# A change to a kernel

A Trainium2 kernel in Tile. Each change is traced through the code before it is run; then its result is given, and at the end why.

## The inputs

From the reference program:

~~~python
D_MODEL = 2048
BATCH = 1
SEQ = 1024
DEPTH = 1
N_MIXERS = 4
MIX_WIDTH = D_MODEL
RMS_EPS = 1e-6
NEG_INF = -1e30
S5_GROUP = 16
S5_GROUPS = MIX_WIDTH // S5_GROUP
S5_STATE = 64
S5_DT_MIN = 1e-3
S5_DT_MAX = 1e-1
DIFF_HEADS = 16
DIFF_HEAD_DIM = MIX_WIDTH // (2 * DIFF_HEADS)
Q_BLOCK = 128
MOBA_HEADS = 16
MOBA_HEAD_DIM = MIX_WIDTH // MOBA_HEADS
MOBA_BLOCK = 256
MOBA_TOPK = 3
MOBA_Q_CHUNK = 16
SWA_Q_HEADS = 32
SWA_KV_HEADS = 4
SWA_HEAD_DIM = MIX_WIDTH // SWA_Q_HEADS
SWA_WINDOW = 128
kernel_name = 'hybrid_s5_diff_moba_swa_trunk'
_drawn_inputs = setup_inputs
def setup_inputs(seed: int = 0) -> dict:
    key = jax.random.key(seed)
    ks = jax.random.split(key, 32)
    f32 = jnp.float32
    d, e = D_MODEL, MIX_WIDTH
    n_a, n_b, n_c, n_d = (_n_layers_of(0), _n_layers_of(1), _n_layers_of(2), _n_layers_of(3))
    g, p, c = S5_GROUPS, S5_STATE, S5_GROUP
    def nrm(k, shape, scale):
        return jax.random.normal(k, shape, f32) * scale
    swa_cols = SWA_Q_HEADS * SWA_HEAD_DIM + 2 * SWA_KV_HEADS * SWA_HEAD_DIM + e
    n_idx = jnp.arange(p, dtype=f32)
    return {
        'x': nrm(ks[0], (BATCH, SEQ, d), 1.0),
        'pre_norm': 1.0 + nrm(ks[1], (DEPTH, d), 0.02),
        'post_norm': 1.0 + nrm(ks[2], (DEPTH, d), 0.02),
        's5_w_in': nrm(ks[3], (n_a, d, 2 * e), d ** -0.5),
        's5_a_re': -0.5 + nrm(ks[4], (n_a, g, p), 0.01),
        's5_a_im': math.pi * n_idx + nrm(ks[5], (n_a, g, p), 0.01),
        's5_log_dt': jax.random.uniform(ks[6], (n_a, g), f32, math.log(S5_DT_MIN), math.log(S5_DT_MAX)),
        's5_b_re': nrm(ks[7], (n_a, g, p, c), (2 * c) ** -0.5),
        's5_b_im': nrm(ks[8], (n_a, g, p, c), (2 * c) ** -0.5),
        's5_c_re': nrm(ks[9], (n_a, g, c, p), 0.5),
        's5_c_im': nrm(ks[10], (n_a, g, c, p), 0.5),
        's5_d': nrm(ks[11], (n_a, e), 1.0),
        's5_w_glu': nrm(ks[12], (n_a, e, e), e ** -0.5),
        's5_b_glu': nrm(ks[13], (n_a, e), 0.01),
        's5_w_out': nrm(ks[14], (n_a, e, d), e ** -0.5),
        'diff_w_in': nrm(ks[15], (n_b, d, 4 * e), d ** -0.5),
        'diff_lq1': nrm(ks[16], (n_b, DIFF_HEAD_DIM), 0.1),
        'diff_lk1': nrm(ks[17], (n_b, DIFF_HEAD_DIM), 0.1),
        'diff_lq2': nrm(ks[18], (n_b, DIFF_HEAD_DIM), 0.1),
        'diff_lk2': nrm(ks[19], (n_b, DIFF_HEAD_DIM), 0.1),
        'diff_subln': 1.0 + nrm(ks[20], (n_b, 2 * DIFF_HEAD_DIM), 0.02),
        'diff_w_out': nrm(ks[21], (n_b, e, d), e ** -0.5),
        'moba_w_in': nrm(ks[22], (n_c, d, 4 * e), d ** -0.5),
        'moba_w_out': nrm(ks[23], (n_c, e, d), e ** -0.5),
        'swa_w_in': nrm(ks[24], (n_d, d, swa_cols), d ** -0.5),
        'swa_sinks': nrm(ks[25], (n_d, SWA_Q_HEADS), 0.5),
        'swa_w_out': nrm(ks[26], (n_d, e, d), e ** -0.5),
    }
def setup_inputs(seed=0):
    import zlib
    import numpy as np
    out = dict(_drawn_inputs(seed))
    spreads = {}
    factors = {'post_norm': 3.904, 's5_a_re': 8.0, 's5_b_glu': 8.0}
    for name, (base, spread) in spreads.items():
        noise = np.random.default_rng([zlib.crc32(name.encode()), seed]).standard_normal(out[name].shape)
        drawn = base * np.exp(spread * noise) if base else spread * noise
        out[name] = jnp.asarray(drawn.astype(out[name].dtype))
    for name, factor in factors.items():
        out[name] = (out[name] * factor).astype(out[name].dtype)
    return out
~~~

## The kernel

This version passes the check below.

~~~python
import math
from collections import deque
from contextlib import ExitStack
import concourse.bass as bass
import concourse.tile as tile
from concourse import mybir
from concourse._compat import with_exitstack
F32 = mybir.dt.float32
F32R = mybir.dt.float32r
I32 = mybir.dt.int32
AF = mybir.ActivationFunctionType
OP = mybir.AluOpType
AX = mybir.AxisListType
EPS = 1e-6
NS = 8
NK = 128
GC = 16
NP = 64
MAGIC = 1.5 * 2.0 ** 23
def _poly(op, v, out, z, coefs):
    op(v.tensor_scalar, out, z, coefs[0], coefs[1], op0=OP.mult, op1=OP.add)
    for c in coefs[2:]:
        op(v.tensor_tensor, out, out, z, op=OP.mult)
        op(v.tensor_scalar, out, out, c, None, op0=OP.add)
def _exp(op, v, pool, out, x, shape):
    xc = pool.tile(shape, F32, name="ex_x")
    n = pool.tile(shape, F32, name="ex_n")
    r = pool.tile(shape, F32, name="ex_r")
    p = pool.tile(shape, F32, name="ex_p")
    e = pool.tile(shape, I32, name="ex_e")
    op(v.tensor_scalar, xc, x, -87.0, 88.0, op0=OP.max, op1=OP.min)
    op(v.tensor_scalar, n, xc, 1.44269504088896341, MAGIC, op0=OP.mult, op1=OP.add)
    op(v.tensor_scalar, n, n, -MAGIC, None, op0=OP.add)
    op(v.scalar_tensor_tensor, r, n, -0.693359375, xc, op0=OP.mult, op1=OP.add)
    op(v.scalar_tensor_tensor, r, n, 2.12194440e-4, r, op0=OP.mult, op1=OP.add)
    _poly(op, v, p, r, [1.9875691500e-4, 1.3981999507e-3, 8.3334519073e-3, 4.1665795894e-2,
                        1.6666665459e-1, 5.0000001201e-1])
    op(v.tensor_tensor, p, p, r, op=OP.mult)
    op(v.tensor_tensor, p, p, r, op=OP.mult)
    op(v.tensor_tensor, p, p, r, op=OP.add)
    op(v.tensor_scalar, p, p, 1.0, None, op0=OP.add)
    op(v.tensor_scalar, e, n, 127.0, 2.0 ** 23, op0=OP.add, op1=OP.mult)
    op(v.tensor_tensor, out, p, e.bitcast(F32), op=OP.mult)
def _rsqrt(nc, pool, dst, var, tag, n=1):
    v = nc.vector
    r = pool.tile([128, n], F32, name=tag + "_r")
    t = pool.tile([128, n], F32, name=tag + "_t")
    nc.scalar.activation(r, var, AF.Sqrt)
    v.reciprocal(r, r)
    v.tensor_tensor(t, r, r, op=OP.mult)
    v.tensor_tensor(t, t, var, op=OP.mult)
    v.tensor_scalar(t, t, -0.5, 1.5, op0=OP.mult, op1=OP.add)
    v.tensor_tensor(dst, r, t, op=OP.mult)
@with_exitstack
def s5_trunk_kernel(ctx: ExitStack, tc: tile.TileContext, x, pre_norm, post_norm, w_in, a_re, a_im,
                    log_dt, b_re, b_im, c_re, c_im, d_skip, w_glu, b_glu, w_out, out):
    nc = tc.nc
    v, act, pe = nc.vector, nc.scalar, nc.tensor
    D = x.shape[2]
    KT = D // 128
    G = D // GC
    HB = G // 4
    E2 = 2 * D
    x, out = x[0], out[0]
    w_in, w_glu, w_out = w_in[0], w_glu[0], w_out[0]
    consts = ctx.enter_context(tc.tile_pool(name="consts", bufs=1))
    actp = ctx.enter_context(tc.tile_pool(name="acts", bufs=4 * KT))
    wp = ctx.enter_context(tc.tile_pool(name="weights", bufs=3))
    ev = ctx.enter_context(tc.tile_pool(name="evac", bufs=3))
    ps = ctx.enter_context(tc.tile_pool(name="psum", bufs=4, space=bass.MemoryType.PSUM))
    dram = ctx.enter_context(tc.tile_pool(name="scratch", bufs=1, space=bass.MemoryType.DRAM))
    ctx.enter_context(tc.manual_schedule())
    def bank(tag):
        return ps.tile([128, 512], F32, tag=tag, name="ps_" + tag)
    pieces = []
    units = [(0, (0,)), (1, (0,)), (0, (1,)), (1, (1,))] + [(t, (0, 1)) for t in range(2, 2 * KT)]
    for t, _ in units:
        for k0 in range(0, KT, 4):
            pieces.append(("in", t, k0))
    for half in range(2):
        for n in range(D // 512):
            for kt in range(KT):
                pieces.append(("glu", n, kt))
        for n in range(D // 512):
            for kt in range(KT):
                pieces.append(("out", n, kt))
    last = len(pieces) - KT
    raw_t, hi_t, lo_t = {}, {}, {}
    def rows_cg(w, kt, c0):
        n = w.shape[1]
        return bass.AP(tensor=w.tensor, offset=w.offset + kt * 128 * n + c0,
                       ap=[[n, GC], [GC * n, 8], [1, 512]])
    def load_piece(i, ahead=False):
        if i >= len(pieces) or i >= last and not ahead:
            return
        kind, a, b = pieces[i]
        r = wp.tile([128, 512], F32, name="w_raw") if i < last else ev.tile([128, 512], F32, name="ev")
        raw_t[i] = r
        if kind == "in":
            src = w_in[b * 128:(b + 4) * 128, a * 128:(a + 1) * 128].rearrange("(k p) n -> p k n", p=128)
            nc.sync.dma_start(r.rearrange("p (k n) -> p k n", k=4), src)
        else:
            nc.sync.dma_start(r, rows_cg(w_glu if kind == "glu" else w_out, b, a * 512))
    def split_piece(i):
        if i >= len(pieces) or i not in raw_t:
            return
        r = raw_t.pop(i)
        if i >= last:
            h, l = actp.tile([128, 512], F32R, name="act"), actp.tile([128, 512], F32R, name="act")
        else:
            h, l = wp.tile([128, 512], F32R, name="w_hi"), wp.tile([128, 512], F32R, name="w_lo")
        if pieces[i][0] == "out":
            rv, hv, lv = r, h, l
        else:
            rv = r.rearrange("p (j g c) -> p j c g", j=4, c=GC)
            hv = h.rearrange("p (j c g) -> p j c g", j=4, c=GC)
            lv = l.rearrange("p (j c g) -> p j c g", j=4, c=GC)
        act.activation(hv, rv, AF.Copy)
        v.tensor_tensor(lv, rv, hv.bitcast(F32), op=OP.subtract)
        hi_t[i], lo_t[i] = h, l
    ident = consts.tile([128, 128], F32)
    kio = consts.tile([128, 128], F32)
    cmask = consts.tile([128, GC], F32)
    sgn = consts.tile([128, 1], F32)
    hpi = consts.tile([128, 1], F32)
    nc.gpsimd.iota(kio, pattern=[[1, 128]], base=0, channel_multiplier=-1,
                   allow_small_or_imprecise_dtypes=True)
    v.tensor_scalar(ident, kio, 0.0, None, op0=OP.is_equal)
    nc.gpsimd.iota(kio, pattern=[[1, 128]], base=0, channel_multiplier=0,
                   allow_small_or_imprecise_dtypes=True)
    v.tensor_tensor(cmask, ident[:, 0:16], ident[:, 32:48], op=OP.add)
    v.tensor_tensor(cmask, cmask, ident[:, 64:80], op=OP.add)
    v.tensor_tensor(cmask, cmask, ident[:, 96:112], op=OP.add)
    v.memset(sgn[0:64], 1.0)
    v.memset(sgn[64:128], -1.0)
    v.memset(hpi, math.pi / 2)
    gain = consts.tile([128, KT], F32)
    bhalf = consts.tile([128, KT], F32)
    dcol = consts.tile([128, HB], F32)
    tab2 = consts.tile([128, 3, G // 2], F32)
    tab_d = dram.tile([128, HB, 264], F32, name="tab_d")
    pw_d = dram.tile([8, G, 2, NP], F32, name="pw_d")
    bb_d = dram.tile([GC, G, 2, NP], F32, name="bb_d")
    u_d = [dram.tile([NS, GC, 8, NK], F32, name=f"u_d{t}") for t in range(KT)]
    g_d = [dram.tile([NS, GC, 8, NK], F32, name=f"g_d{t}") for t in range(KT)]
    z_d = [dram.tile([2, 128, 512], F32, name=f"z_d{t}") for t in range(KT)]
    NHP = 3
    hp_d = [dram.tile([128, 2, 128], F32, name=f"hp_d{i}") for i in range(NHP)]
    xk = x.rearrange("(k s) d -> s k d", s=NS)
    NQ = KT // 4
    p0 = ExitStack()
    keep = p0.enter_context(tc.tile_pool(name="keep", bufs=1))
    p0s = ExitStack()
    sm = p0s.enter_context(tc.tile_pool(name="small", bufs=1))
    ldt = sm.tile([G, 1], F32, name="ldt")
    lr = sm.tile([G, NP], F32, name="lr")
    li = sm.tile([G, NP], F32, name="li")
    gtmp = sm.tile([2 * KT, 128], F32, name="gtmp")
    dtmp = sm.tile([HB, 4, 32], F32, name="dtmp")
    rstd = sm.tile([128, NS], F32, name="rstd")
    var = sm.tile([128, NS], F32, name="var")
    ssq = sm.tile([128, NS, NQ], F32, name="ssq")
    act.activation(rstd[:, 0:1], hpi, AF.Sqrt)
    nc.gpsimd.dma_start(gtmp[:KT], pre_norm[0].rearrange("(k p) -> k p", p=128))
    nc.gpsimd.dma_start(gtmp[KT:], b_glu[0].rearrange("(k p) -> k p", p=128))
    v.memset(dtmp, 0.0)
    nc.gpsimd.dma_start(dtmp[:, :, :GC], d_skip[0].rearrange("(h j c) -> h j c", j=4, c=GC))
    hT = {}
    dg = {}
    xa = {}
    for s in range(4):
        for c in range(NQ):
            t = actp.tile([128, 512], F32, name="act")
            nc.sync.dma_start(t, xk[s][:, c * 512:(c + 1) * 512])
            xa[s, c] = t
    load_piece(0)
    for t, src in ((ldt, log_dt.rearrange("a g -> g a")), (lr, a_re[0]), (li, a_im[0])):
        nc.sync.dma_start(t, src)
    load_piece(1)
    load_piece(2)
    for half in range(2):
        for kt in range(KT):
            hT[kt, half] = (actp.tile([128, 512], F32R, name="act"), actp.tile([128, 512], F32R, name="act"))
    p0x = ExitStack()
    xp = p0x.enter_context(tc.tile_pool(name="xload", bufs=4))
    def load_x(s):
        t = xp.tile([128, D], F32, name="x_t")
        nc.sync.dma_start(t, xk[s])
        for c in range(NQ):
            xa[s, c] = t[:, c * 512:(c + 1) * 512]
    sqa = ev.tile([128, 512], F32, name="ev_t", bufs=2)
    sqv = ev.tile([128, 512], F32, name="ev")
    def sq_x(s, c):
        if c % 2 == 0:
            act.activation(sqa, xa[s, c], AF.Square, accum_out=ssq[:, s, c:c + 1])
        else:
            v.scalar_tensor_tensor(sqv, xa[s, c], 1.0, xa[s, c], op0=OP.mult, op1=OP.mult,
                                   accum_out=ssq[:, s, c:c + 1])
    def rstd_x(s0, n):
        c = slice(s0, s0 + n)
        v.tensor_reduce(var[:, c], ssq[:, c], axis=AX.X, op=OP.add)
        v.tensor_scalar(var[:, c], var[:, c], 1.0 / D, EPS, op0=OP.mult, op1=OP.add)
        _rsqrt(nc, sm, rstd[:, c], var[:, c], "xr%d" % n, n)
        for s in range(s0, s0 + n):
            dg[s] = xp.tile([128, 128], F32, name="dg%d" % (s % 4), bufs=1)
            v.tensor_scalar(dg[s], ident, rstd[:, s:s + 1], None, op0=OP.mult)
    def trans_x(half, kt, bk=None, js=(0, 1, 2, 3)):
        if kt >= KT:
            return
        pb = bank("s") if bk is None else bk
        c, o = divmod(kt * 128, 512)
        for j in js:
            pe.matmul(pb[:, j * 128:(j + 1) * 128], lhsT=xa[4 * half + j, c][:, o:o + 128], rhs=dg[4 * half + j],
                      start=True, stop=True)
        if js[-1] < 3:
            return pb
        h, l = hT[kt, half]
        act.activation(h, pb, AF.Copy, scale=gain[:, kt:kt + 1])
        v.scalar_tensor_tensor(l, pb, gain[:, kt:kt + 1], h.bitcast(F32), op0=OP.mult, op1=OP.subtract)
    ops = deque()
    def fill(n):
        for _ in range(n):
            if ops:
                ops.popleft()()
    def chain(lst):
        def op(f, *a, **k):
            lst.append(lambda: f(*a, **k))
        return op
    def small(name):
        return sm.tile([G, NP], F32, name=name)
    def merge(a, b):
        while a or b:
            for q in (a, b):
                if q:
                    ops.append(q.popleft())
    op = chain(ops)
    dt = sm.tile([G, 1], F32, name="dt")
    _exp(op, v, sm, dt, ldt, [G, 1])
    mag, th, lrdt = small("mag"), small("th"), small("lrdt")
    op(v.tensor_scalar, th, li, dt, None, op0=OP.mult)
    op(v.tensor_scalar, lrdt, lr, dt, None, op0=OP.mult)
    qa, qb = deque(), deque()
    _exp(chain(qa), v, sm, mag, lrdt, [G, NP])
    op = chain(qb)
    n_, r_, z_ = small("n_"), small("r_"), small("z_")
    op(v.tensor_scalar, n_, th, 2.0 / math.pi, MAGIC, op0=OP.mult, op1=OP.add)
    op(v.tensor_scalar, n_, n_, -MAGIC, None, op0=OP.add)
    op(v.scalar_tensor_tensor, r_, n_, -1.5703125, th, op0=OP.mult, op1=OP.add)
    op(v.scalar_tensor_tensor, r_, n_, -4.837512969970703125e-4, r_, op0=OP.mult, op1=OP.add)
    op(v.scalar_tensor_tensor, r_, n_, -7.54978995489188e-8, r_, op0=OP.mult, op1=OP.add)
    op(v.tensor_tensor, z_, r_, r_, op=OP.mult)
    sn, cs = small("sn"), keep.tile([G, NP], F32, name="cs")
    _poly(op, v, sn, z_, [-1.9515295891e-4, 8.3321608736e-3, -1.6666654611e-1])
    op(v.tensor_tensor, sn, sn, z_, op=OP.mult)
    op(v.tensor_tensor, sn, sn, r_, op=OP.mult)
    op(v.tensor_tensor, sn, sn, r_, op=OP.add)
    merge(qa, qb)
    op = chain(qa)
    _poly(op, v, cs, z_, [2.443315711809948e-5, -1.388731625493765e-3, 4.166664568298827e-2])
    op(v.tensor_tensor, cs, cs, z_, op=OP.mult)
    op(v.tensor_scalar, cs, cs, -0.5, None, op0=OP.add)
    op(v.tensor_tensor, cs, cs, z_, op=OP.mult)
    op(v.tensor_scalar, cs, cs, 1.0, None, op0=OP.add)
    op = chain(qb)
    m_, am, cq, sq_ = small("m_"), small("am"), small("cq"), keep.tile([G, NP], F32, name="sq_")
    op(v.tensor_scalar, m_, n_, 0.25, MAGIC, op0=OP.mult, op1=OP.add)
    op(v.tensor_scalar, m_, m_, -MAGIC, None, op0=OP.add)
    op(v.scalar_tensor_tensor, m_, m_, -4.0, n_, op0=OP.mult, op1=OP.add)
    op(v.tensor_scalar, am, m_, -1.0, None, op0=OP.mult)
    op(v.tensor_tensor, am, am, m_, op=OP.max)
    op(v.tensor_scalar, cq, am, -1.0, 1.0, op0=OP.mult, op1=OP.add)
    op(v.tensor_scalar, sq_, am, -1.0, 2.0, op0=OP.mult, op1=OP.add)
    op(v.tensor_tensor, sq_, sq_, m_, op=OP.mult)
    merge(qa, qb)
    pw = keep.tile([G, 9, 2, NP], F32, name="pw")
    pr, pi = pw[:, :, 0], pw[:, :, 1]
    ta = sm.tile([G, 4, NP], F32, name="ta")
    tb = sm.tile([G, 4, NP], F32, name="tb")
    ab_r, ab_i = pr[:, 1], pi[:, 1]
    op = chain(ops)
    op(v.tensor_tensor, ta[:, 0], cs, cq, op=OP.mult)
    op(v.tensor_tensor, tb[:, 0], sn, sq_, op=OP.mult)
    op(v.tensor_tensor, ta[:, 1], sn, cq, op=OP.mult)
    op(v.tensor_tensor, tb[:, 1], cs, sq_, op=OP.mult)
    op(v.tensor_tensor, ta[:, 0], ta[:, 0], tb[:, 0], op=OP.subtract)
    op(v.tensor_tensor, ta[:, 1], ta[:, 1], tb[:, 1], op=OP.add)
    op(v.tensor_tensor, ab_r, ta[:, 0], mag, op=OP.mult)
    op(v.tensor_tensor, ab_i, ta[:, 1], mag, op=OP.mult)
    op = chain(qa)
    den, fr, fi, am1, t3, t4 = z_, sq_, cs, cq, lrdt, th
    op(v.tensor_tensor, den, lr, lr, op=OP.mult)
    op(v.tensor_tensor, t4, li, li, op=OP.mult)
    op(v.tensor_scalar, am1, ab_r, -1.0, None, op0=OP.add)
    op(v.tensor_tensor, den, den, t4, op=OP.add)
    op(v.tensor_tensor, t3, am1, lr, op=OP.mult)
    op(v.tensor_tensor, t4, ab_i, li, op=OP.mult)
    op(v.reciprocal, den, den)
    op(v.tensor_tensor, t3, t3, t4, op=OP.add)
    op(v.tensor_tensor, t4, am1, li, op=OP.mult)
    op(v.tensor_tensor, fr, t3, den, op=OP.mult)
    op(v.tensor_tensor, t3, ab_i, lr, op=OP.mult)
    op(v.tensor_tensor, t3, t3, t4, op=OP.subtract)
    op(v.tensor_tensor, fi, t3, den, op=OP.mult)
    ch = keep.tile([G, 3, NP], F32, name="ch")
    tau = sn
    op(v.tensor_tensor, am, mag, mag, op=OP.mult)
    op(v.tensor_scalar, tau, r_, 4.0 / math.pi, None, op0=OP.mult)
    op(v.tensor_tensor, am, am, am, op=OP.mult)
    op(v.tensor_scalar, m_, tau, MAGIC, -MAGIC, op0=OP.add, op1=OP.add)
    op(v.tensor_tensor, ch[:, 0], am, am, op=OP.mult)
    op(v.tensor_tensor, tau, tau, m_, op=OP.subtract)
    op(v.tensor_scalar, ch[:, 1], tau, 96.0, -96.0, op0=OP.add, op1=OP.add)
    op(v.tensor_tensor, ch[:, 2], tau, ch[:, 1], op=OP.subtract)
    op = chain(qb)
    op(v.memset, pr[:, 0], 1.0)
    op(v.memset, pi[:, 0], 0.0)
    for lo_, n in ((1, 1), (2, 2), (4, 4)):
        sa = slice(1, 1 + n)
        so = slice(1 + lo_, 1 + lo_ + n)
        br = pr[:, lo_:lo_ + 1].to_broadcast([G, n, NP])
        bi = pi[:, lo_:lo_ + 1].to_broadcast([G, n, NP])
        op(v.tensor_tensor, ta[:, :n], pr[:, sa], br, op=OP.mult)
        op(v.tensor_tensor, tb[:, :n], pi[:, sa], bi, op=OP.mult)
        op(v.tensor_tensor, pr[:, so], ta[:, :n], tb[:, :n], op=OP.subtract)
        op(v.tensor_tensor, ta[:, :n], pr[:, sa], bi, op=OP.mult)
        op(v.tensor_tensor, tb[:, :n], pi[:, sa], br, op=OP.mult)
        op(v.tensor_tensor, pi[:, so], ta[:, :n], tb[:, :n], op=OP.add)
    merge(qb, qa)
    def vec_gain():
        pb = bank("s")
        pe.transpose(pb[:, :2 * KT], gtmp, ident[:2 * KT, :2 * KT])
        v.tensor_copy(gain, pb[:, :KT])
    def vec_rest():
        bperm = sm.tile([2 * KT, 128], F32, name="bperm")
        v.tensor_copy(bperm.rearrange("k (c g) -> k c g", c=GC), gtmp.rearrange("k (g c) -> k c g", c=GC))
        pb = bank("s")
        pe.transpose(pb[:, :2 * KT], bperm, ident[:2 * KT, :2 * KT])
        v.tensor_scalar(bhalf, pb[:, KT:2 * KT], 0.5, None, op0=OP.mult)
        pb = bank("s")
        pe.transpose(pb[:, :HB], dtmp.rearrange("h j c -> h (j c)"), ident[:HB, :HB])
        v.tensor_copy(dcol, pb[:, :HB])
    x_done = []
    def prep():
        while ops:
            fill(3)
            yield
        while not x_done:
            yield
        vec_rest()
        p0x.close()
        p0s.close()
        p1 = ExitStack()
        big = p1.enter_context(tc.tile_pool(name="prep", bufs=1))
        craw = big.tile([G, GC, 2, NP], F32, name="tabA")
        brw = big.tile([G, 2, NP, GC], F32, name="tabB")
        nc.gpsimd.dma_start(craw[:, :, 0], c_re[0])
        nc.gpsimd.dma_start(craw[:, :, 1], c_im[0])
        nc.gpsimd.dma_start(brw[:, 0], b_re[0])
        nc.gpsimd.dma_start(brw[:, 1], b_im[0])
        nc.gpsimd.dma_start(pw_d.rearrange("t g f p -> g t (f p)"), pw[:, :8].rearrange("g t f p -> g t (f p)"))
        yield
        pb = bank("s")
        for i in range(3):
            pe.transpose(pb[:NP, i * G:(i + 1) * G], ch[:, i], ident[:G, :G])
        pv = pb[:NP, :3 * G].rearrange("p (i q a) -> p i q a", i=3, a=2)
        v.tensor_copy(tab2[:NP], pv[:, :, :, 0])
        v.tensor_copy(tab2[NP:], pv[:, :, :, 1])
        yield
        pst = big.tile([128, HB, 2, 4, 9], F32, name="st3")
        for f, p in enumerate((pr, pi)):
            po = pst[:, :, f].rearrange("p h g t -> p t h g")
            for t0 in range(0, 9, 4):
                nt = min(4, 9 - t0)
                pb = bank("s")
                for j in range(nt):
                    pe.transpose(pb[:NP, j * G:(j + 1) * G], p[:, t0 + j], ident[:G, :G])
                pv = pb[:NP, :nt * G].rearrange("p (t h g) -> p t h g", t=nt, g=4)
                act.activation(po[:NP, t0:t0 + nt], pv, AF.Copy)
                v.tensor_copy(po[NP:, t0:t0 + nt], pv)
                yield
        nc.gpsimd.dma_start(tab_d[:, :, 192:264], pst.rearrange("p h f g t -> p h (f g t)"))
        def transposed(src, st, scale):
            o = st.rearrange("p h g c -> p c h g")
            for c0 in range(0, GC, 4):
                pb = bank("s")
                for j in range(4):
                    pe.transpose(pb[:, j * G:(j + 1) * G], src(c0 + j), ident[:G, :G])
                pv = pb[:, :4 * G].rearrange("p (c h g) -> p c h g", c=4, g=4)
                act.activation(o[:, c0:c0 + 4], pv, AF.Copy, scale=scale)
                yield pv, slice(c0, c0 + 4)
        st = big.tile([128, HB, 2, 4, GC], F32, name="st12")
        o2 = st[:, :, 1].rearrange("p h g c -> p c h g")
        for pv, c in transposed(lambda c: craw[:, c].rearrange("g a p -> g (a p)"), st[:, :, 0], sgn):
            v.tensor_scalar(o2[0:64, c], pv[64:128], -1.0, None, op0=OP.mult)
            v.tensor_scalar(o2[64:128, c], pv[0:64], -1.0, None, op0=OP.mult)
            yield
        nc.gpsimd.dma_start(tab_d[:, :, 0:128], st.rearrange("p h f g c -> p h (f g c)"))
        bb = big.tile([G, GC, 2, NP], F32, name="tabA")
        bsw = brw.rearrange("g a p c -> g a c p")
        frb = fr[:, None, :].to_broadcast([G, 8, NP])
        fib = fi[:, None, :].to_broadcast([G, 8, NP])
        for c0 in (0, 8):
            sl = slice(c0, c0 + 8)
            for o, a, b, op in ((0, 0, 1, OP.subtract), (1, 1, 0, OP.add)):
                t1 = ev.tile([128, 512], F32, name="ev_t", bufs=2).rearrange("g (c p) -> g c p", c=8)[:G]
                t2 = ev.tile([128, 512], F32, name="ev").rearrange("g (c p) -> g c p", c=8)[:G]
                v.tensor_tensor(t1, bsw[:, a, sl], frb, op=OP.mult)
                v.tensor_tensor(t2, bsw[:, b, sl], fib, op=OP.mult)
                yield
                v.tensor_tensor(bb[:, sl, o], t1, t2, op=op)
                yield
        nc.gpsimd.dma_start(bb_d.rearrange("c g f p -> g c (f p)"), bb.rearrange("g c a p -> g c (a p)"))
        st = big.tile([128, HB, 4, GC], F32, name="st3")
        yield
        yield
        for _ in transposed(lambda c: bb[:, c].rearrange("g a p -> g (a p)"), st, 1.0):
            yield
        nc.gpsimd.dma_start(tab_d[:, :, 128:192], st.rearrange("p h g c -> p h (g c)"))
        zpad = ev.tile([128, 128], F32, name="ev_t", bufs=2)
        v.memset(zpad, 0.0)
        for i in range(NHP):
            nc.gpsimd.dma_start(hp_d[i][:, 0], zpad)
        p1.close()
        p0.close()
        yield
    s5s = ExitStack()
    s5 = None
    S_b = []
    def s5_begin():
        nonlocal s5
        s5 = s5s.enter_context(tc.tile_pool(name="s5", bufs=1))
        t = s5.tile([128, 4, NK], F32, name="S")
        v.memset(t, 0.0)
        S_b.append(t)
    C0 = math.sqrt(2.0 / math.pi)
    rot = [128, 2, 2, NK]
    def s5_steps(h):
        st = {}
        blk, o = divmod(h, 2)
        def tab():
            st["t"] = s5.tile([128, 264], F32, name="tab", bufs=2)
            nc.sync.dma_start(st["t"], tab_d[:, h])
        def tab_in():
            n = G * 2 * NP
            st["P"] = s5.tile([128, 4, 2, NP], F32, name="pw")
            st["B"] = s5.tile([128, 4, 2, NP], F32, name="bb")
            a = pw_d[0, 4 * h]
            nc.sync.dma_start(st["P"].rearrange("p g f n -> p (g f n)"),
                              bass.AP(tensor=a.tensor, offset=a.offset, ap=[[n, 8], [0, GC], [1, 512]]))
            a = bb_d[0, 4 * h]
            nc.sync.dma_start(st["B"].rearrange("p g f n -> p (g f n)"),
                              bass.AP(tensor=a.tensor, offset=a.offset, ap=[[0, 8], [n, GC], [1, 512]]))
        def out_coef(part):
            t = st["t"]
            def cf(i):
                return t[:, 192 + 36 * i:228 + 36 * i].rearrange("p (g t) -> p g t", g=4)[:, :, :, None] \
                    .to_broadcast([128, 4, 9, GC])
            def fld(f):
                return t[:, 64 * f:64 * f + 64].rearrange("p (g c) -> p g c", g=4)[:, :, None, :] \
                    .to_broadcast([128, 4, 9, GC])
            if part == 0:
                st["Q"] = s5.tile([128, 4, 9, GC], F32, name="Q", bufs=2)
                v.tensor_tensor(st["Q"], cf(0), fld(0), op=OP.mult)
            elif part == 1:
                st["tmp"] = s5.tile([128, 4, 9, GC], F32, name="otmp")
                v.tensor_tensor(st["tmp"], cf(1), fld(1), op=OP.mult)
            else:
                v.tensor_tensor(st["Q"], st["Q"], st["tmp"], op=OP.add)
        def in_coef(part):
            P, B = st["P"], st["B"]
            shp = [128, 4, 2, NP]
            if part == 0:
                st["wa"] = s5.tile(shp, F32, name="rotcb")
                v.tensor_tensor(st["wa"], P[:, :, 0:1].to_broadcast(shp), B, op=OP.mult)
            elif part == 1:
                st["wb"] = s5.tile(shp, F32, name="rotsb")
                v.tensor_tensor(st["wb"], P[:, :, 1:2].to_broadcast(shp), B, op=OP.mult)
            else:
                W = st["W1"] = s5.tile([128, 4, 2, NP], F32, name="W1", bufs=2)
                v.tensor_tensor(W[:, :, 0], st["wa"][:, :, 0], st["wb"][:, :, 1], op=OP.subtract)
                v.tensor_tensor(W[:, :, 1], st["wa"][:, :, 1], st["wb"][:, :, 0], op=OP.add)
        def phase(i):
            if i == 0:
                st["w"] = s5.tile([128, 2, NK], F32, name="ph_w")
                st["m"] = s5.tile([128, 2, NK], F32, name="ph_m")
            w, m = st["w"], st["m"]
            if i < 2:
                q = 2 * h + i
                f1 = tab2[:, 1, q:q + 1]
                v.tensor_scalar(m[:, i], kio, f1, MAGIC, op0=OP.mult, op1=OP.add)
                v.tensor_scalar(m[:, i], m[:, i], -MAGIC, None, op0=OP.add)
                v.scalar_tensor_tensor(w[:, i], kio, f1, m[:, i], op0=OP.mult, op1=OP.subtract)
                v.scalar_tensor_tensor(w[:, i], kio, tab2[:, 2, q:q + 1], w[:, i], op0=OP.mult, op1=OP.add)
            else:
                v.tensor_scalar(m, w, -0.25, -0.25, op0=OP.is_lt, op1=OP.add)
                v.tensor_tensor(m, m, w, op=OP.add)
        def sincos():
            w, m = st["w"], st["m"]
            c = s5.tile([128, 2, NK], F32, name="cos", bufs=2)
            s = s5.tile([128, 2, NK], F32, name="sin", bufs=2)
            act.activation(w, w, AF.Abs)
            act.activation(m, m, AF.Abs)
            act.activation(c, w, AF.Sin, bias=hpi, scale=-2.0 * math.pi)
            act.activation(s, m, AF.Sin, bias=hpi, scale=-2.0 * math.pi)
            st["cb"] = c[:, None].to_broadcast(rot)
            st["sb"] = s[:, None].to_broadcast(rot)
        def build():
            pb = st["Hp"] = bank("s")
            for g in range(4):
                pe.matmul(pb[32 * g:32 * g + 32, :128], lhsT=st["t"][:, 128 + 16 * g:128 + 16 * g + 32],
                          rhs=st["Q"][:, g, :8].rearrange("p t c -> p (t c)"), start=True, stop=True,
                          tile_position=(0, 32 * g))
        def evac():
            hs = st["hs"] = s5.tile([128, 128], F32, name="H")
            act.activation(hs[:, GC:], st["Hp"][:, GC:128], AF.Copy)
            v.scalar_tensor_tensor(hs[:, :GC], cmask, dcol[:, h:h + 1], st["Hp"][:, :GC], op0=OP.mult, op1=OP.add)
            hp = hp_d[h % NHP]
            nc.gpsimd.dma_start(hp[:, 1], hs)
            t = st["T"] = s5.tile([128, 4, 128], F32, name="T", bufs=2)
            for g in range(4):
                a = hp[32 * g:32 * g + GC].rearrange("c a b -> c (a b)")
                nc.gpsimd.dma_start(t[:, g], bass.AP(tensor=a.tensor, offset=a.offset + 16,
                                                     ap=[[16, 8], [256, 16], [1, 128]]))
        def load_u():
            st["U"] = s5.tile([128, 4, NK], F32, name="U", bufs=2)
            nc.sync.dma_start(st["U"], u_d[blk].rearrange("s c g k -> (s c) g k")[:, 4 * o:4 * o + 4])
        def chunk_in():
            pb = bank("s")
            pv = st["pv"] = pb.rearrange("p (h i k) -> p h i k", h=2, i=2)
            for hh in range(2):
                for i in range(2):
                    for par in range(2):
                        pe.matmul(pv[64 * par:64 * par + 64, hh, i],
                                  lhsT=st["W1"][:, 2 * i + par, hh],
                                  rhs=st["U"][:, 2 * i + par], start=True, stop=True, tile_position=(0, 64 * par))
        def times(src, which):
            st["A" if which == "cb" else "B"] = s5.tile(rot, F32, name="rot" + which)
            v.tensor_tensor(st["A" if which == "cb" else "B"], st[src], st[which], op=OP.mult)
        def unrot():
            V = st["V"] = s5.tile(rot, F32, name="rotV")
            v.tensor_tensor(V[:, 0], st["A"][:, 0], st["B"][:, 1], op=OP.add)
            v.tensor_tensor(V[:, 1], st["A"][:, 1], st["B"][:, 0], op=OP.subtract)
        def scan():
            X = st["X"] = s5.tile(rot, F32, name="rotX")
            for i in range(2):
                r8 = tab2[:, 0, 2 * h + i:2 * h + i + 1].to_broadcast([128, NK])
                for hh in range(2):
                    v.tensor_tensor_scan(X[:, hh, i], r8, st["V"][:, hh, i], 0.0, op0=OP.mult, op1=OP.add)
        def state(par):
            S = S_b[0].rearrange("p (i a) k -> p a i k", a=2)
            n = NK - 1
            sl = slice(64 * par, 64 * par + 64)
            A, B = st["A"], st["B"]
            v.tensor_tensor(S[0:64, par, :, 1:], A[sl, 0, :, :n], B[sl, 1, :, :n], op=OP.subtract)
            v.tensor_tensor(S[64:128, par, :, 1:], A[sl, 1, :, :n], B[sl, 0, :, :n], op=OP.add)
        def output():
            pb = st["y"] = bank("s")
            py = pb.rearrange("p (g k) -> p g k", g=4)
            for g in range(4):
                pe.matmul(py[:, g], lhsT=st["T"][:, g], rhs=st["U"][:, g], start=True, stop=False)
                pe.matmul(py[:, g], lhsT=st["Q"][:, g, 1:].rearrange("p t c -> p (t c)"), rhs=S_b[0][:, g],
                          start=False, stop=True)
        def gelu(i):
            y = st["y"]
            if i == 0:
                t = st["gt"] = s5.tile([128, 512], F32, name="gel_t")
                act.activation(t, y, AF.Square)
                act.activation(t, t, AF.Copy, scale=C0 * 0.044715, bias=C0)
            elif i == 1:
                v.tensor_tensor(st["gt"], st["gt"], y, op=OP.mult)
            elif i == 2:
                act.activation(st["gt"], st["gt"], AF.Tanh)
            else:
                g = s5.tile([128, 512], F32, name="gel_g", bufs=2)
                v.scalar_tensor_tensor(g, st["gt"], 1.0, y, op0=OP.add, op1=OP.mult)
                nc.gpsimd.dma_start(g_d[blk].rearrange("s c g k -> (s c) g k")[:, 4 * o:4 * o + 4],
                                    g.rearrange("p (g k) -> p g k", g=4))
        return [(0, tab, ()), (1, tab_in, ()), (8, in_coef, (0,)), (9, in_coef, (1,)), (10, in_coef, (2,)),
                (12, phase, (0,)), (13, phase, (1,)), (14, phase, (2,)),
                (15, out_coef, (0,)), (16, out_coef, (1,)), (17, out_coef, (2,)), (18, sincos, ()),
                (22, build, ()), (26, evac, ()), (34, load_u, ()), (44, chunk_in, ()),
                (48, times, ("pv", "cb")), (49, times, ("pv", "sb")), (50, unrot, ()), (51, scan, ()),
                (52, times, ("X", "cb")), (53, times, ("X", "sb")), (54, state, (0,)), (55, state, (1,)),
                (62, output, ()), (65, gelu, (0,)), (67, gelu, (1,)), (68, gelu, (2,)), (70, gelu, (3,))]
    TICK = 26
    thunks = {}
    def at(slot, f, *a):
        thunks.setdefault(slot, []).append((f, a))
    def plan(start):
        at(start, s5_begin)
        for h in range(HB):
            for off, f, a in s5_steps(h):
                at(start + TICK * h + off, f, *a)
    slot = [0]
    bg = [prep()]
    def advance(n):
        for _ in range(n):
            if bg[0] is not None and slot[0] >= BG0:
                if next(bg[0], 0) == 0:
                    bg[0] = None
                    plan(slot[0] + 14)
            for f, a in thunks.pop(slot[0], []):
                f(*a)
            slot[0] += 1
    def flush():
        while bg[0] is not None or thunks:
            advance(1)
    BG0 = KT
    PI = [0]
    LA, SA = 3, 2
    def begin_piece():
        i = PI[0]
        PI[0] += 1
        load_piece(i + LA)
        split_piece(i + SA)
        return hi_t.pop(i), lo_t.pop(i)
    gact = {}
    def load_g(half, kt, pool=ev):
        r = pool.tile([128, 512], F32, name="ev")
        q = nc.sync if half == 0 else nc.gpsimd
        q.dma_start(r.rearrange("p (s k) -> p s k", s=4),
                    g_d[kt].rearrange("s c g k -> (c g) s k")[:, 4 * half:4 * half + 4])
        return r
    def split_g(half, kt, r):
        h, l = actp.tile([128, 512], F32R, name="act"), actp.tile([128, 512], F32R, name="act")
        act.activation(h, r, AF.Copy)
        v.tensor_tensor(l, r, h.bitcast(F32), op=OP.subtract)
        gact[kt, half] = (h, l)
    pending = deque()
    evw = {}
    def evac_unit(t, h, p, i):
        if t < KT:
            o = ev.tile([128, 4, NK], F32, name="ev")
            act.activation(o[:, ::-1], p.rearrange("p (s k) -> p s k", s=4), AF.Copy)
            dst = u_d[t].rearrange("s c g k -> (c g) s k")[:, 4 * (1 - h):4 * (1 - h) + 4]
            nc.sync.dma_start(dst, o)
        elif i == 0:
            w = evw[h] = ev.tile([128, 512], F32, name="ev_t", bufs=2)
            act.activation(w, p, AF.Tanh, scale=0.5)
        else:
            o = ev.tile([128, 512], F32, name="ev")
            v.scalar_tensor_tensor(o, evw[h], 1.0, p, op0=OP.add, op1=OP.mult)
            (nc.sync if t < 2 * KT - 2 else nc.gpsimd).dma_start(z_d[t - KT][h], o)
    for s in range(2):
        for c in range(NQ):
            sq_x(s, c)
    rstd_x(0, 2)
    vec_gain()
    NE = min(7, KT)
    pp0 = {0: bank("d")}
    first = [trans_x(0, k, None if k < 4 else bank("d"), (0, 1)) for k in range(NE)]
    for s in (2, 3):
        for c in range(NQ):
            sq_x(s, c)
        rstd_x(s, 1)
        if s == 3:
            split_piece(0)
        for k in range(NE):
            trans_x(0, k, first[k], (s,))
    split_piece(1)
    hooks = {}
    def hook(ui, kt, f, *a):
        hooks.setdefault((ui, kt), []).append((f, a))
    for i in range(4 * NQ):
        hook(0, i * KT // (4 * NQ), sq_x, 4 + i // NQ, i % NQ)
    hook(1, 0, rstd_x, 4, 4)
    for k in range(4):
        hook(1, KT - 4 + k, trans_x, 1, k)
    xload = {0: (4,), 1: (5,), 2: (6,), 3: (7,)} if KT == 16 else {0: (4, 5, 6, 7)}
    for ui, (t, halves) in enumerate(units):
        pp = {h: bank("d") for h in halves} if ui else pp0
        lastz = ui == len(units) - 1
        for k0 in range(0, KT, 4):
            i = PI[0]
            wh, wl = begin_piece()
            for s in xload.get(i, ()):
                load_x(s)
            for j in range(4):
                kt = k0 + j
                js = slice(j * 128, (j + 1) * 128)
                tg = [(pp[h], hT[kt, h][0], hT[kt, h][1]) for h in halves]
                for o, xh, xl in tg:
                    pe.matmul(o, lhsT=wh[:, js], rhs=xh, start=kt == 0, stop=False)
                for o, xh, xl in tg:
                    pe.matmul(o, lhsT=wh[:, js], rhs=xl, start=False, stop=False)
                for o, xh, xl in tg:
                    pe.matmul(o, lhsT=wl[:, js], rhs=xh, start=False, stop=kt == KT - 1)
                if ui == 0:
                    trans_x(0, kt + NE)
                if ui == 2:
                    trans_x(1, kt + 4)
                for f, a in hooks.get((ui, kt), ()):
                    f(*a)
                if ui == 2 and kt == KT - 1:
                    x_done.append(1)
                advance(len(halves))
                for _ in range(len(halves)):
                    if pending and pending[0][0] <= slot[0]:
                        evac_unit(*pending.popleft()[1])
                if lastz:
                    split_g(0, kt, graw[kt])
        for i in range(1 if t < KT else 2):
            for h in pp:
                pending.append((slot[0] + 4 + 2 * i, (t, h, pp[h], i)))
        if KT < 16 or lastz:
            while pending:
                evac_unit(*pending.popleft()[1])
        if ui == len(units) - 2:
            flush()
            s5s.close()
            fin = ctx.enter_context(tc.tile_pool(name="fin", bufs=1))
            pgain = fin.tile([128, D], F32, name="pgain")
            nc.gpsimd.dma_start(pgain, bass.AP(tensor=post_norm.tensor, offset=post_norm.offset, ap=[[0, 128], [1, D]]))
            gp = ExitStack()
            gpool = gp.enter_context(tc.tile_pool(name="graw", bufs=KT))
            graw = [load_g(0, kt, gpool) for kt in range(KT)]
    gp.close()
    NC = D // 512
    ok = out.rearrange("(k s) d -> s k d", s=NS)
    front, back = deque(), deque()
    groups = [0]
    def step(kt):
        if front:
            front.popleft()()
        elif back:
            back.popleft()()
    def ahead(n, load, use):
        got = {}
        def item(i):
            if i < n:
                got[i] = load(i)
            if i >= 2:
                use(i - 2, got.pop(i - 2))
        for i in range(n + 2):
            back.append(lambda i=i: item(i))
    def banks():
        groups[0] += 1
        return [bank("ds"[groups[0] % 2]) for _ in range(4)]
    def load_z(half, m, zt):
        zt[m] = fin.tile([128, 512], F32, name="zl", bufs=2)
        nc.gpsimd.dma_start(zt[m], z_d[m][half])
    def glu_evac(half, m, p, yact, zt):
        st = []
        def gate():
            z = zt[m]
            q = ev.tile([128, 512], F32, name="ev_t", bufs=2)
            st.append(q)
            f = fin.tile([128, 512], F32, name="gf")
            act.activation(q, p, AF.Tanh, scale=0.25, bias=bhalf[:, m:m + 1])
            gh, gl = gact[m, half]
            v.tensor_tensor(f, gh.bitcast(F32), gl.bitcast(F32), op=OP.add)
            v.scalar_tensor_tensor(q, q, 1.0, z, op0=OP.add, op1=OP.mult)
            if m % 4 < 2:
                load_z(half, m + 2, zt)
            v.tensor_tensor(q, q, f, op=OP.mult)
        def split():
            q = st[0]
            h, l = actp.tile([128, 512], F32R, name="act"), actp.tile([128, 512], F32R, name="act")
            act.activation(h, q, AF.Copy)
            v.tensor_tensor(l, q, h.bitcast(F32), op=OP.subtract)
            yact[m] = (h, l)
        return [gate, split]
    def out_evac(n, s, p, Y, ysum):
        cs_ = slice(n * 512, (n + 1) * 512)
        j = ev.tile([128, 512], F32, name="ev_t", bufs=2)
        act.activation(j, p, AF.Square, accum_out=ysum[:, s, n:n + 1])
        v.tensor_tensor(Y[:, s, cs_], p, pgain[:, cs_], op=OP.mult)
    def out_scale(s0, n, ysum, yr):
        sl = slice(s0, s0 + n)
        yv = fin.tile([128, n], F32, name="yv%d" % n)
        v.tensor_reduce(yv, ysum[:, sl], axis=AX.X, op=OP.add)
        v.tensor_scalar(yv, yv, 1.0 / (64.0 * D), EPS, op0=OP.mult, op1=OP.add)
        _rsqrt(nc, fin, yr[:, sl], yv, "yr%d" % n, n)
        v.tensor_scalar(yr[:, sl], yr[:, sl], 0.125, None, op0=OP.mult)
    def out_x(half, s, n):
        xr = ev.tile([128, 512], F32, name="ev") if n % 2 or half == 0 else fin.tile([128, 512], F32, name="zl", bufs=2)
        (nc.gpsimd if half == 0 else nc.sync).dma_start(xr, xk[4 * half + s][:, n * 512:(n + 1) * 512])
        return xr
    def out_final(half, s, n, Y, yr, xr):
        cs_ = slice(n * 512, (n + 1) * 512)
        v.scalar_tensor_tensor(Y[:, s, cs_], Y[:, s, cs_], yr[:, s:s + 1], xr, op0=OP.mult, op1=OP.add)
        (nc.gpsimd if half == 0 else act).dma_start(ok[4 * half + s][:, cs_], Y[:, s, cs_])
    for half in range(2):
        yact = {}
        for n in range(NC):
            pp = banks()
            zt = {}
            for kt in range(KT):
                wh, wl = begin_piece()
                gh, gl = gact[kt, half]
                for j in range(4):
                    js = slice(j * 128, (j + 1) * 128)
                    pe.matmul(pp[j], lhsT=wh[:, js], rhs=gh, start=kt == 0, stop=False)
                    pe.matmul(pp[j], lhsT=wh[:, js], rhs=gl, start=False, stop=False)
                    pe.matmul(pp[j], lhsT=wl[:, js], rhs=gh, start=False, stop=kt == KT - 1)
                step(kt)
                if kt >= KT - 2:
                    load_z(half, 4 * n + kt - (KT - 2), zt)
            for j in range(4):
                front.extend(glu_evac(half, 4 * n + j, pp[j], yact, zt))
        if KT < 8:
            while front:
                front.popleft()()
        if half == 0:
            ahead(KT, lambda kt: load_g(1, kt), lambda kt, r: split_g(1, kt, r))
        ysum = fin.tile([128, 4, NC], F32, name="ysum", bufs=2)
        yr = fin.tile([128, 4], F32, name="yr", bufs=2)
        if half == 0:
            finY = ctx.enter_context(tc.tile_pool(name="finY", bufs=1))
        Y = finY.tile([128, 4, D], F32, name="Y")
        for n in range(NC):
            pp = banks()
            if half == 1 and n == NC - 1:
                break
            for kt in range(KT):
                wh, wl = begin_piece()
                yh, yl = yact[kt]
                if half == 1 and n == NC - 2:
                    load_piece(last + kt, True)
                    split_piece(last + kt - 2)
                for s in range(4):
                    ss = slice(s * 128, (s + 1) * 128)
                    pe.matmul(pp[s], lhsT=yh[:, ss], rhs=wh, start=kt == 0, stop=False)
                    pe.matmul(pp[s], lhsT=yh[:, ss], rhs=wl, start=False, stop=False)
                    pe.matmul(pp[s], lhsT=yl[:, ss], rhs=wh, start=False, stop=kt == KT - 1)
                step(kt)
            for s in range(4):
                front.append(lambda n=n, s=s, p=pp[s], Y=Y, ys=ysum: out_evac(n, s, p, Y, ys))
        if half == 0:
            back.append(lambda ys=ysum, yr=yr: out_scale(0, 4, ys, yr))
            ahead(4 * NC, lambda i: out_x(0, i // NC, i % NC),
                  lambda i, xr, Y=Y, yr=yr: out_final(0, i // NC, i % NC, Y, yr, xr))
    n = NC - 1
    ws = []
    for s in range(4):
        ss = slice(s * 128, (s + 1) * 128)
        xr = {}
        for kt in range(KT):
            if s == 0:
                if NC == 1:
                    load_piece(last + kt, True)
                split_piece(last + kt + min(2, KT - 1 - kt) if NC > 1 else last + kt)
                ws.append((hi_t.pop(last + kt), lo_t.pop(last + kt)))
            wh, wl = ws[kt]
            yh, yl = yact[kt]
            pe.matmul(pp[s], lhsT=yh[:, ss], rhs=wh, start=kt == 0, stop=False)
            pe.matmul(pp[s], lhsT=yh[:, ss], rhs=wl, start=False, stop=False)
            pe.matmul(pp[s], lhsT=yl[:, ss], rhs=wh, start=False, stop=kt == KT - 1)
            step(kt)
            if kt == KT // 2:
                for c in range(NC):
                    xr[c] = out_x(1, s, c)
        while front:
            front.popleft()()
        out_evac(n, s, pp[s], Y, ysum)
        out_scale(s, 1, ysum, yr)
        for c in range(NC):
            out_final(1, s, c, Y, yr, xr[c])
_INS = ['x', 'pre_norm', 'post_norm', 's5_w_in', 's5_a_re', 's5_a_im', 's5_log_dt', 's5_b_re', 's5_b_im',
        's5_c_re', 's5_c_im', 's5_d', 's5_w_glu', 's5_b_glu', 's5_w_out']
def kernel(**inputs):
    import numpy as np
    import concourse.bacc as bacc
    from concourse.bass_utils import run_bass_kernel_spmd
    nc = bacc.Bacc("TRN2", target_bir_lowering=False, num_devices=1)
    arrays, args = {}, []
    for name in _INS:
        a = np.ascontiguousarray(inputs[name])
        arrays[f"in_{name}_dram"] = a
        args.append(nc.dram_tensor(f"in_{name}_dram", a.shape, mybir.dt.from_np(a.dtype), kind="ExternalInput").ap())
    shape = tuple(inputs['x'].shape)
    args.append(nc.dram_tensor("out_0_dram", shape, F32, kind="ExternalOutput").ap())
    with tile.TileContext(nc) as tc:
        s5_trunk_kernel(tc, *args)
    r = run_bass_kernel_spmd(nc, [arrays], core_ids=[0])
    return r.results[0]["out_0_dram"]
~~~

## The check

Each version is built for the chip and then run in the instruction-level simulator with its race detector on. The run must end, and the outputs must be finite and agree with the reference within bounds. A version can fail by a data race, a semaphore race, a deadlock, NaN or inf, wrong values, a read of memory that it has not written, or a refusal by the build. The simulator fills memory that was never written with NaN and refuses most reads of bytes that still belong to an earlier tile. Tile gives a tile its slot at its first write; tiles of one tag take their slots in the order in which the code first writes them, while other ready work may be reordered; a deadlock over slots is found when the kernel is built.

## Change 1, to the kernel above

~~~diff
--- before.py
+++ after.py
@@ -329,7 +329,7 @@
     def vec_gain():
         pb = bank("s")
         pe.transpose(pb[:, :2 * KT], gtmp, ident[:2 * KT, :2 * KT])
-        v.tensor_copy(gain, pb[:, :KT])
+        return pb
     def vec_rest():
         bperm = sm.tile([2 * KT, 128], F32, name="bperm")
         v.tensor_copy(bperm.rearrange("k (c g) -> k c g", c=GC), gtmp.rearrange("k (g c) -> k c g", c=GC))
@@ -641,18 +641,16 @@
             o = ev.tile([128, 512], F32, name="ev")
             v.scalar_tensor_tensor(o, evw[h], 1.0, p, op0=OP.add, op1=OP.mult)
             (nc.sync if t < 2 * KT - 2 else nc.gpsimd).dma_start(z_d[t - KT][h], o)
-    for s in range(2):
-        for c in range(NQ):
-            sq_x(s, c)
-    rstd_x(0, 2)
-    vec_gain()
-    NE = min(7, KT)
+    NE = min(6, KT)
     pp0 = {0: bank("d")}
-    first = [trans_x(0, k, None if k < 4 else bank("d"), (0, 1)) for k in range(NE)]
-    for s in (2, 3):
+    gps = vec_gain()
+    first = [bank("s" if k < 3 else "d") for k in range(NE)]
+    for s in range(4):
         for c in range(NQ):
             sq_x(s, c)
         rstd_x(s, 1)
+        if s == 1:
+            v.tensor_copy(gain, gps[:, :KT])
         if s == 3:
             split_piece(0)
         for k in range(NE):
~~~

### Trace

1. The diff in order:
   - `vec_gain` now ends in `return pb`; its `v.tensor_copy(gain, pb[:, :KT])` is gone. This touches one PSUM tile of tag "s" and `gain`.
   - The block for s = 0, 1, with `rstd_x(0, 2)` and the early `vec_gain()`, is removed. `NE` becomes 6.
   - `pp0` is kept (tag "d"), then `gps = vec_gain()`.
   - `first` is now a list of bare banks: "s" for k < 3, otherwise "d".
   - The loop covers s = 0..3, each with `rstd_x(s, 1)` and six `trans_x(0, k, first[k], (s,))`. `v.tensor_copy(gain, gps[:, :KT])` is issued at s == 1.

2. PSUM count. The pool has `bufs=4` and two tags of [128, 512] fp32, which is 2 KiB or one bank per tile, so 8 banks in all.
   - Tag "s" in the order of first writes: `gps`, then `first[0]`, `first[1]`, `first[2]`. That makes 4.
   - Tag "d": `first[3]`, `first[4]`, `first[5]` at s = 0, then `pp0` at the first piece matmul. That makes 4.
   - Does any fifth tile need a slot before one can be released? The next "s" tile is `trans_x(0, kt + NE)` at ui = 0, kt = 0, which is k = 6. It takes the slot of `gps`, whose last accessor is the copy at s == 1, issued long before. The next "s" tiles, k = 7 to 9, follow the evacuations of `first[0]` to `first[2]`, issued at s == 3.
   - The next "d" tile is unit 1's `bank("d")`. It follows `first[3]`, which was also evacuated at s == 3.
   - No fifth tile waits on a later instruction, so the counts fit exactly.

3. Could `gps` create a cycle between PE and VectorE?
   - PE order: the transpose of `gtmp`, then `pe.matmul(pb[:, j * 128:(j + 1) * 128], ...)` for s = 0, k = 0..5, then s = 1, and so on.
   - VectorE order: squares and `rstd_x` for s = 0, the same for s = 1, the gain copy, then s = 2.
   - The transpose needs only `gtmp`, which comes from two gpsimd DMAs issued earlier, and `ident`, built at the top.
   - The s = 0 matmuls wait for `dg[0]`, made by `rstd_x(0, 1)`, which needs no PSUM. The copy waits only for the transpose, which is first on PE.
   - Every edge points backwards in issue order, so the chain ends.

4. Is `gain` written before it is read? Its readers are in `trans_x`: `act.activation(h, pb, AF.Copy, scale=gain[:, kt:kt + 1])` and the VectorE line after it. Both are reached only when `js[-1] < 3` is false.
   - s = 0: js = (0,), so the function returns `pb`.
   - s = 1 and s = 2: it returns likewise.
   - s = 3: it reads `gain`.
   The copy is issued at s == 1, after `rstd_x(1, 1)`, so the write precedes the reads, and Tile supplies the cross-engine wait. The shapes match: `gtmp` is [32, 128], the transpose fills `gps[:, :32]` on 128 partitions, and columns 0..15 go to `gain` [128, 16]. The copy has one PSUM input on VectorE, which is legal.

5. Is each bank fully written before evacuation? For `first[k]`, s = 0 writes columns 0..127, s = 1 writes 128..255, s = 2 writes 256..383 and s = 3 writes 384..511. The read of the whole `pb` comes after the fourth.
   The matmuls carry `start=True, stop=True`, and each clears the written-bits of its bank. The Trainium skill's PSUM page says that such a start clears bits and not data, and that only a later non-start matmul would be affected. None of these blocks accumulates, and `pp0` lies in its own bank, so the six interleaved groups keep their values.

6. `rstd_x(s, 1)` at s = 0 and 1. `c = slice(0, 1)` gives `ssq[:, c]` as [128, 1, 4], reduced on X into `var[:, c]` [128, 1].
   - The four `ssq` columns for s come from `sq_x(s, c)`, c = 0..3, just before: c even on ScalarE, c odd on VectorE.
   - `_rsqrt` uses tags "xr1_r" and "xr1_t", now four times instead of twice. The `small` pool has `bufs=1`, so each later tile waits for the previous one's last read, `v.tensor_tensor(dst, r, t, ...)`, issued before it. The "xr2" tiles disappear, so SBUF shrinks.
   - `rstd[:, 0:1]` also has the warm-up `act.activation(rstd[:, 0:1], hpi, AF.Sqrt)`. The new write to column 0 is a tracked write-after-write on another engine.

7. The `dg` tiles: names dg0..dg3 with `bufs=1`, first written for s = 0..3 in order. `rstd_x(4, 4)` reuses them at hook (1, 0). The last reader of the first set is `trans_x(0, 15)`. With NE = 6 that call falls at kt = 9 of unit 0, where kt + 6 = 15; kt = 10 gives 16 and returns. That is one trip later than with 7, yet still before unit 1.

8. Does the shorter lead starve `hT`? `hT[0..5, 0]` are written at s == 3. In unit 0, kt = 0 writes `hT[6, 0]`, kt = 3 writes `hT[9, 0]`, and kt = 9 writes `hT[15, 0]`. The matmuls of kt = 6, 9 and 15 read them, each six trips later. No k is skipped or doubled.

9. The "act" tag has 4·16 = 64 slots. The sixteen `xa` tiles and the 32 half-0 tiles make 48. Half 1 starts at unit 1, kt = 12: 16 tiles fit, and the rest take the slots of `xa`, whose last reads were at unit 0, kt = 9. The first-write order is the same, k ascending, h then l.

10. `split_piece(0)` at s == 3 still precedes the six evacuations, and `split_piece(1)` follows the loop. `load_piece(0..2)` were issued earlier, so `raw_t` holds both. `sqa` and `sqv` remain single tiles rewritten in order, with their last use at `sq_x(7, 3)` in unit 0.

11. Weighing: the arithmetic on each row and column is unchanged, only its order moves. The riskiest new access is the delayed `gain` copy out of `gps` while tag "s" is completely full. It is closed by `if s == 1: v.tensor_copy(gain, gps[:, :KT])`, which stands before both the s == 3 readers and the next "s" tile. No fault was found, so the forecast is that the version passes.

Verdict before the run: it passes the check (chance of passing: 94 in 100).

### Result

The version passed the check.

## Why change 1 passed

A near version deadlocked:

~~~text
DeadlockException: Deadlock detected!
Tile ps_s_349 (needed by I-350, InstMatmult from kernel.py::331) is waiting for a slot of tag 's' of pool 'psum' (bufs=4); all of that tag's slots are held by ps_s_303, ps_s_304, ps_s_305, ps_s_306.
Tile w_raw_427 (needed by I-428, InstDMACopy from kernel.py::101) is waiting for a slot of tag 'w_raw' (without tag= or offset=, a tile's tag is its name) of pool 'weights' (bufs=3); all of that tag's slots are held by w_raw_197, w_raw_202, w_raw_204.
If the tiles on a line above must be live at the same time, raise bufs= for their tag or give some of them another tag.
  line 870, in kernel: with tile.TileContext(nc) as tc:
~~~

From that version to this one:

~~~diff
--- before.py
+++ after.py
@@ -330,5 +330,5 @@
         pb = bank("s")
         pe.transpose(pb[:, :2 * KT], gtmp, ident[:2 * KT, :2 * KT])
-        v.tensor_copy(gain, pb[:, :KT])
+        return pb
     def vec_rest():
         bperm = sm.tile([2 * KT, 128], F32, name="bperm")
@@ -642,7 +642,8 @@
             v.scalar_tensor_tensor(o, evw[h], 1.0, p, op0=OP.add, op1=OP.mult)
             (nc.sync if t < 2 * KT - 2 else nc.gpsimd).dma_start(z_d[t - KT][h], o)
-    NE = min(7, KT)
+    NE = min(6, KT)
     pp0 = {0: bank("d")}
-    first = [bank("s" if k < 4 else "d") for k in range(NE)]
+    gps = vec_gain()
+    first = [bank("s" if k < 3 else "d") for k in range(NE)]
     for s in range(4):
         for c in range(NQ):
@@ -650,5 +651,5 @@
         rstd_x(s, 1)
         if s == 1:
-            vec_gain()
+            v.tensor_copy(gain, gps[:, :KT])
         if s == 3:
             split_piece(0)
~~~

The weak place is tag "s" of `psum`, with `bufs=4`. The `first` banks are freed only at s == 3, by evacuations that read `gain`, so whatever produces `gain` must have its slot before they fill the tag.

Here `gps = vec_gain()` puts the transpose first, and `bank("s" if k < 3 else "d")` with `min(6, KT)` takes three more "s" slots: four in all. Tag "d" holds three `first` banks and `pp0`, also four. The copy at s == 1 needs no new bank, and the next "s" tile, for k = 6, takes the slot of `gps`.

The near version gave four "s" slots to `first` and called `vec_gain()` at s == 1, a fifth "s" tile. The message shows this: `ps_s_349`, needed by I-350 at the transpose, waits while `ps_s_303` to `ps_s_306` hold the tag. Those four can be released only after the s == 3 evacuations, which need the `gain` that this transpose feeds. That is the cycle.

The `w_raw_427` line is likely a consequence: the three held `w_raw` tiles are freed by splits that come behind the stuck work.

The rule, from the code and the message, is that a tag's slots must cover every tile held until a result arrives and, besides them, any further tile of that tag that the result needs, unless that further tile is first written, and its last read is done, before the held tiles fill the tag. In the passing kernel above, `vec_gain()` preceded the `first` banks and its copy followed at once.

The trace in hindsight. The forecast was right. Step 2 decided it, by counting `gps` and three `first` banks in tag "s" and three `first` banks and `pp0` in tag "d". Step 3 supplied the other half: the transpose stands first on PE and waits only for `gtmp` and `ident`. Step 4 showed that `gain` is not read before s == 3, when the `first` banks are evacuated, which is why the `first` banks stay held so long. The result settles, for the build and the simulator, the doubts over slot counts, the order of `gain`, and the reuse of the `dg` and `act` tiles. Behaviour on a chip was not run.

To carry over. When a prologue holds several PSUM banks of one tag open until an evacuation, count the slots left in that tag for any tile that produces an operand of that evacuation, and check that this tile is first written before the tag fills.
